# A change to a kernel

A Trainium2 kernel in raw Bass. Each change is traced through the code before it is run; then its result is given, and at the end why.

## The inputs

From the reference program:

~~~python
D_MODEL = 1024
BATCH = 1
SEQ = 256
DEPTH = 2
GRID_W = 64
CTX_LEN = 256
D_MIX = D_MODEL
CONF_W = D_MIX // 4
SCONV_W = D_MIX // 4
LRU_W = D_MIX // 2
MIX_HEAD_DIM = 64
MIX_HEADS = D_MIX // MIX_HEAD_DIM
CONF_K = 31
SCONV_K = 3
LRU_CONV_K = 4
CONF_PAD = ((CONF_K - 1) // 2, (CONF_K - 1) // 2)
SCONV_PAD = ((SCONV_K - 1) // 2, (SCONV_K - 1) // 2)
LRU_PAD = (LRU_CONV_K // 2, LRU_CONV_K - 1 - LRU_CONV_K // 2)
LRU_HEAD_DIM = 64
LRU_HEADS = LRU_W // LRU_HEAD_DIM
LRU_C = 8.0
D_FF = ((8 * D_MODEL // 3 + 127) // 128) * 128
N_EXPERTS = 8
TOP_K = 2
N_DENSE = (DEPTH + 1) // 2
N_MOE = DEPTH // 2
EPS = 1e-6
SPLITS = (CONF_W, 2 * CONF_W, 2 * CONF_W + SCONV_W, 2 * CONF_W + 2 * SCONV_W,
          2 * CONF_W + 3 * SCONV_W, 2 * CONF_W + 3 * SCONV_W + LRU_W)
W_IN_COLS = 2 * CONF_W + 3 * SCONV_W + 2 * LRU_W
C_X_START = SPLITS[4]
C_X_END = SPLITS[5]
kernel_name = 'hybrid_conformer_shortconv_rglru_moe_dit'
~~~

The reference program's inputs, by name, type and shape:

~~~text
x: float32 [1, 256, 1024]
c: float32 [1, 1024]
ctx: float32 [1, 256, 1024]
c_ctx: float32 [1024]
w_mod: float32 [2, 1024, 6144]
b_mod: float32 [2, 6144]
g_norm1: float32 [2, 1024]
g_norm2: float32 [2, 1024]
w_in: float32 [2, 1024, 2304]
conf_w: float32 [2, 31, 256]
conf_b: float32 [2, 256]
conf_ln_g: float32 [2, 256]
conf_ln_b: float32 [2, 256]
sconv_w: float32 [2, 3, 256]
lru_conv_w: float32 [2, 4, 512]
lru_conv_b: float32 [2, 512]
lru_wa: float32 [2, 2, 8, 64, 64]
lru_ba: float32 [2, 2, 512]
lru_wx: float32 [2, 2, 8, 64, 64]
lru_bx: float32 [2, 2, 512]
lru_lam: float32 [2, 2, 512]
g_mix: float32 [2, 1024]
w_out: float32 [2, 1024, 1024]
ffn_w1: float32 [1, 1024, 2816]
ffn_w3: float32 [1, 1024, 2816]
ffn_w2: float32 [1, 2816, 1024]
router_w: float32 [1, 1024, 8]
router_b: float32 [1, 8]
moe_w1: float32 [1, 8, 1024, 2816]
moe_w3: float32 [1, 8, 1024, 2816]
moe_w2: float32 [1, 8, 2816, 1024]
g_final: float32 [1024]
~~~

## The kernel

This version passes the check below. Parts that the changes do not touch are left out, as marked.

~~~python
import concourse.bass as bass
from concourse import mybir
from contextlib import ExitStack
F32 = mybir.dt.float32
F32R = mybir.dt.float32r
I32 = mybir.dt.int32
U32 = mybir.dt.uint32
ALU = mybir.AluOpType
ACT = mybir.ActivationFunctionType
AXX = mybir.AxisListType.X
P = 128
D = 1024
KD = D // P
NC = 256
NX = 256
T = NC + NX
# ... lines 17 to 19 left out
KF = DFF // P
KG = KF // 2
# ... lines 22 to 38 left out
CW = 2048
RAW = 5
SPL = 3
WIN_ORDER = [0, 1, 4, 3, 2, 5, 6, 7, 8]
# ... lines 43 to 51 stand in the diff
GATHER = UP + 4
UPC = [(m, 2 * q, 2, 1024 * g, 1024) for g in range(2) for m in range(2) for q in range(4)]
# ... lines 54 to 79 left out
def table(parts):
    row, out = 0, []
    for name, rows in parts:
# ... lines 83 to 86 left out
TABLES, COLS = [], 0
# ... lines 88 to 113 left out
SPLIT = [("w_in", 0, c) for c in WIN_ORDER] + [("w_out", 0, c) for c in range(NWOUT)]
for _g in range(2):
    SPLIT += [("up", _g, i) for i in range(KG)] + [("down", _g, d) for d in range(KD)]
# ... lines 117 to 131 stand in the diff
    return chunks
CHUNKS = schedule()
POS = {c: n for n, c in enumerate(CHUNKS)}
def width(c):
    return KG * P if c[0] == "down" else CW
def program(nc, a, out, known, marks):
    def at(*name):
        return known[name] if known else 1
    ctx = ExitStack()
    with ctx:
        def sem(name):
            return ctx.enter_context(nc.semaphore(name))
        cursor = [-(-nc.sbuf_base // 64) * 64]
        def sb(name, shape, dt=F32):
            size = 4
            for s in shape[1:]:
                size *= s
            t = nc.alloc_sbuf_tensor_at(name, shape, dt, offset=cursor[0])
            cursor[0] += -(-size // 32) * 32
            return t
        ident = sb("ident", [P, P])
        ones_d = sb("ones_d", [P, P])
        ones_h = sb("ones_h", [P, KD, HEADS])
# ... lines 155 to 163 stand in the diff
        clp = sb("clp", [P, 16])
        cln = sb("cln", [P, 16])
        xT = sb("xT", [P, KD, T])
        raw = sb("raw", [P, RAW, CW])
        w_hi = sb("w_hi", [P, SPL, CW], F32R)
        w_lo = sb("w_lo", [P, SPL, CW], F32R)
        gates_at = cursor[0]
        G = sb("G", [P, 16, P])
        raw_x = nc.alloc_sbuf_tensor_at("raw_x", [P, CW], F32, offset=cursor[0])
# ... lines 173 to 178 stand in the diff
        h_lo = sb("h_lo", [P, KD, T], F32R)
        rest = cursor[0]
        cxp = sb("cxp", [P, 4, 2, 260])
        xc = sb("xc", [P, 4, T])
# ... lines 183 to 188 left out
        cursor[0] = area
# ... lines 190 to 193 left out
        cursor[0] = rest
        rows_sb = sb("rows_sb", [P, 4, P])
        cursor[0] = rest
        f_hi = sb("f_hi", [P, KG, T], F32R)
        f_lo = sb("f_lo", [P, KG, T], F32R)
        cursor[0] = area
# ... lines 200 to 249 left out
        cursor[0] = gates_at
        one = sb("one", [1, P])
        before = sb("before", [P, P])
# ... lines 253 to 261 left out
        cursor[0] = area
# ... lines 263 to 266 left out
        cursor[0] = area
# ... lines 268 to 270 left out
        bank = [ctx.enter_context(nc.psum_tensor(f"bank{i}", [P, 512], F32)) for i in range(8)]
        MOD, STAT = bank[6], bank[7]
        pe_done, act_done, dve_done, pool_done = sem("pe_done"), sem("act_done"), sem("dve_done"), sem("pool_done")
        table_in, gate_in, rout_in, stored = sem("table_in"), sem("gate_in"), sem("rout_in"), sem("stored")
        raw_in = [sem(f"raw_in{s}") for s in range(RAW)]
# ... lines 276 to 280 left out
        arrived, level = {}, [0] * RAW
# ... lines 282 to 298 left out
        def colv(name, i, n=1):
            return PT[:, COL[name] + i:COL[name] + i + n]
# ... lines 301 to 308 left out
        def grid(ap, s):
            return ap if s == 0 else ap.rearrange("p (r w) -> p r w", r=ROWS)
# ... lines 311 to 317 stand in the diff
                return a["w_out"][l].rearrange("(k p) c -> p k c", p=P)[:, :, 256 * c[2]:256 * c[2] + 256]
            if c[0] == "down":
                w = a["ffn_w2"][0].rearrange("(k p) c -> p k c", p=P)
                return w[:, KG * l:KG * l + KG, P * c[2]:P * c[2] + P]
            return (a["ctx"] if l == 0 else a["x"])[0].rearrange("(t p) c -> p t c", p=P)
        pe_n, act_n, dve_n, pool_n = (Count(marks) for _ in range(4))
        fpe_n, fact_n, fdve_n = (Count(marks) for _ in range(3))
        xpe_n, xact_n, xdve_n = (Count(marks) for _ in range(3))
# ... lines 326 to 335 stand in the diff
            if c[0] == "w_in":
                return dve_done, at("evac", ORD[c])
            if c[0] == "w_out":
                return dve_done, at("xT", "w_out", c[1], 2 * c[2] + 1)
            if c[0] == "up":
                return dve_done, at("hid", c[1], c[2])
            return dve_done, at("xT", "down", c[1], c[2])
# ... lines 343 to 357 left out
        def _(sp):
            def load(c):
                n = POS[c]
                slot = raw[:, n % RAW, :]
                if n >= RAW:
                    sp.wait_ge(free_sem(CHUNKS[n - RAW]), at(*free_name(CHUNKS[n - RAW])))
                if c[0] == "up":
                    dst = slot.rearrange("p (k w c) -> p k w c", k=KD, w=2)
                    f = P * (KG * c[1] + c[2])
                    for w, name in enumerate(("ffn_w1", "ffn_w3")):
# ... lines 368 to 374 stand in the diff
                for w, name in enumerate(("lru_wa", "lru_wx")):
                    for d in range(2):
                        src = a[name][l, d].rearrange("(t u) i j -> u i t j", u=2)
                        for u in range(2):
# ... lines 379 to 396 stand in the diff
                load(c)
            def expert_chunk(e, j, slot, landed):
                if j < UP:
                    m, k0, nk, c0, nc_ = UPC[j]
                    src = a[("moe_w1", "moe_w3")[m]][0].rearrange("e (k p) c -> (e k) p c", p=P)
                    src = src[bass.ds(e * KD + k0, nk), :, c0:c0 + nc_]
                    sp.dma_start(slot.rearrange("p (k c) -> p k c", k=nk), src.rearrange("k p c -> p k c"))\
                      .then_inc(landed[E_SLOT[j]], 16)
                else:
                    src = a["moe_w2"][0].rearrange("e (k p) c -> (e k) p c", p=P)
                    src = src[bass.ds(e * KF + 2 * (j - UP), 2), :, :]
# ... lines 408 to 410 left out
            last = {E_SLOT[j]: j for j in range(PER_EXPERT)}
# ... lines 412 to 467 left out
            sp.wait_ge(fin_dve, at("fin_out"))
            sp.dma_start(out[0].rearrange("(t p) c -> p t c", p=P), fo[:, :, :]).then_inc(stored, 16)
            sp.wait_ge(stored, 16)
        @block.gpsimd
        def _(pool):
            def own():
                if pool_n.n:
                    pool.wait_ge(pool_done, pool_n.n)
            for m, v in ((ident, 0.0), (ones_d, 1.0 / D), (eps, EPS)):
                own()
                nc.gpsimd.memset(m[:, :], v).then_inc(pool_done, pool_n())
            own()
            nc.gpsimd.affine_select(out=ident[:, :], in_=ident[:, :], compare_op=ALU.not_equal, fill=1.0, base=0,
# ... lines 481 to 491 stand in the diff
            flat = ones_h[:, :, :].rearrange("p k h -> p (k h)")
            for h in range(2):
                own()
                nc.gpsimd.memset(flat[64 * h:64 * h + 64, h:h + (HEADS + 2) * (KD - 1) + 1:HEADS + 2], 1.0 / 64)\
                    .then_inc(pool_done, pool_n())
            own()
            nc.gpsimd.memset(G[:, :, :], 0.0).then_inc(pool_done, pool_n("G_zero"))
            for l in range(2):
                pool.wait_ge(pe_done, at("tables") if l == 0 else at("mm", ORD[("down", 1, KD - 1)]))
                own()
                nc.gpsimd.memset(vp[:, :, :], 0.0).then_inc(pool_done, pool_n())
                own()
                nc.gpsimd.memset(sp_[:, :, :], 0.0).then_inc(pool_done, pool_n())
                own()
                nc.gpsimd.memset(cxp[:, :, :, :], 0.0).then_inc(pool_done, pool_n("padded", l))
# ... lines 507 to 565 left out
        def _(pe):
            def mm(dst, lhsT, rhs, first, last):
                return nc.tensor.matmul(dst, lhsT, rhs, start=first, stop=last)
# ... lines 569 to 572 left out
            pe.wait_ge(table_in, 16 * sum(len(parts) for parts, _, _ in TABLES))
            pe.wait_ge(pool_done, at("ident"))
            for n, (_, rows, _) in enumerate(TABLES):
                i = nc.tensor.transpose(STAT[:, P * n:P * n + rows], rows_sb[0:rows, n, :], ident[0:rows, 0:rows])
            i.then_inc(pe_done, pe_n("tables"))
            for s in range(2):
                pe.wait_ge(raw_in[s], 16)
            for d in range(KD):
                if d >= 6:
                    pe.wait_ge(dve_done, at("xT", "in", d - 6))
                for s in range(2):
                    for t in range(2):
# ... lines 585 to 620 stand in the diff
                    pe.wait_ge(act_done, at("sq", l, w, d))
                    mm(STAT[:, ts], ones_d[:, :], sq[:, d % 2, ts], d == 0, d == KD - 1)\
                        .then_inc(pe_done, pe_n("ms", l, w, d))
            def take(c):
                s = ORD[c]
                pe.wait_ge(dve_done, at("lo", s))
                if s >= 3:
                    pe.wait_ge(*evacuated(SPLIT[s - 3]))
                return (w_hi[:, s % SPL, :], w_lo[:, s % SPL, :]), bank[2 * (s % 3):2 * (s % 3) + 2]
            def project(c, ts, ready):
# ... lines 631 to 638 left out
                i.then_inc(pe_done, pe_n("mm", ORD[c]))
            for l in range(2):
                ts = slice(lo[l], T)
# ... lines 642 to 671 stand in the diff
                        i.then_inc(pe_done, pe_n("conf_mean", l))
                    if q == 5:
                        pe.wait_ge(dve_done, at("conf_c", l, 1))
                        for v in range(2):
# ... lines 676 to 687 stand in the diff
                for i8 in range(KD):
                    if i8 >= 4:
                        pe.wait_ge(dve_done, at("y_n", l, i8 - 4))
                    mm(bank[2 + i8 % 4][:, ts], spread[:, i8, :], rs[0:HEADS, ts], True, True)\
                        .then_inc(pe_done, pe_n("head_f", l, i8))
# ... lines 693 to 697 left out
                for g in range(2):
                    for i11 in range(KG):
                        c = ("up", g, i11)
                        w, banks = take(c)
                        for k in range(KD):
                            if g == 0 and i11 == 0:
                                pe.wait_ge(dve_done, at("h_lo", 0, 2, k))
                            for v in range(2):
                                o = 256 * k + P * v
# ... lines 707 to 713 stand in the diff
                        for k in range(KG):
                            if d == 0:
                                pe.wait_ge(dve_done, at("f_lo", g, k))
# ... lines 717 to 723 stand in the diff
                for k in range(KD):
                    pe.wait_ge(act_done, at("h", k))
                    mm(MOD[:, LOGIT + NE * t:LOGIT + NE * t + NE], hT[:, k, P * t:P * t + P], rw[:, k, :], k == 0, False)
                i = mm(MOD[:, LOGIT + NE * t:LOGIT + NE * t + NE], one[:, :], rb[:, :], False, True)
            i.then_inc(pe_done, pe_n("logits"))
            pe.wait_ge(*evacuated(("w_out", 1, NWOUT - 1)))
            for t in range(2):
# ... lines 731 to 733 left out
                i.then_inc(pe_done, pe_n("ht", t))
# ... lines 735 to 742 left out
            def gather(name, part, b):
                src = (ht_hi, ht_lo)[part]
# ... lines 745 to 759 left out
            def x_mm(j):
                slot = raw[:, E_SLOT[j], :]
# ... lines 762 to 788 left out
            def turn_bank_free(j, de, ae, sd, sa, top, s):
# ... lines 790 to 793 left out
                _, kind, n = max(u for u in users if u[0] < j)
# ... lines 795 to 829 left out
            def s_mm(j, n, first):
                sd, sa = n * Ksd, n * Ksa
                slot = s_raw(j)
# ... lines 833 to 869 left out
            def expert(turn_no, top=False, s=True):
                de, ae = turn_no * Kd, turn_no * Ka
                sd, sa = (turn_no * Ksd, turn_no * Ksa) if s else (0, 0)
                first, second = top, isinstance(turn_no, int) and turn_no == 1
# ... lines 874 to 879 left out
                def up(j):
# ... lines 881 to 901 left out
                def down(j):
# ... lines 903 to 1003 left out
        def _(act):
# ... lines 1005 to 1014 left out
            def squares(l, w, ts, ready):
                for d in range(KD):
                    act.wait_ge(dve_done, at("xT", *ready, d))
                    if d >= 2:
                        act.wait_ge(pe_done, at("ms", l, w, d - 2))
                    nc.scalar.activation(sq[:, d % 2, ts], xT[:, d, ts], ACT.Square)\
                        .then_inc(act_done, act_n("sq", l, w, d))
                act.wait_ge(pe_done, at("ms", l, w, KD - 1))
                nc.scalar.activation(rs[:, ts], STAT[:, ts], ACT.Sqrt, bias=eps[:, :])\
                    .then_inc(act_done, act_n("sd", l, w))
            def h_high(l, w, which, dst, name):
                for d in range(KD):
                    act.wait_ge(dve_done, at("t", l, w, d))
                    for s in which:
                        shift = modT[:, l, 8 * (0 if w == 1 else 3) + d, s:s + 1]
                        ap = dst[:, d, tok(s)] if name == "h_hi" else dst[:, d, :]
                        i = nc.scalar.activation(ap, tb[:, d % 2, tok(s)], ACT.Identity, bias=shift)
# ... lines 1032 to 1044 stand in the diff
                if l == 0:
# ... lines 1046 to 1051 stand in the diff
                    act.wait_ge(pe_done, at("mm", s))
                    hi(s + SPL)
                    for t in range(2):
                        last = ("evac", s) if t else ()
# ... lines 1056 to 1068 left out
                        elif c in (7, 8):
                            act.wait_ge(dve_done, at("xc", l, 3))
# ... lines 1071 to 1075 left out
                        i.then_inc(act_done, act_n(*last))
                def gates(d, t):
                    q = 4 * d + t
                    act.wait_ge(pe_done, at("gate", l, q))
                    if d == 1:
# ... lines 1081 to 1087 stand in the diff
                                         bias=colv("lru_bx", 8 * l + q)).then_inc(act_done, act_n("gate_read", l, q))
                    act.wait_ge(act_done, act_n.n - 1)
                    k = 8 * l + q
                    nc.scalar.activation(la[:, t, :], lr[:, t, :], ACT.Exp, scale=cln[:, k:k + 1],
                                         bias=cln[:, k:k + 1]).then_inc(act_done, act_n())
                    nc.scalar.activation(lr[:, t, :], lr[:, t, :], ACT.Tanh, scale=clp[:, k:k + 1],
                                         bias=clp[:, k:k + 1]).then_inc(act_done, act_n())
                    act.wait_ge(act_done, act_n.n - 1)
                    nc.scalar.activation(lm[:, t, :], la[:, t, :], ACT.Square).then_inc(act_done, act_n("a2", l, q))
                act.wait_ge(dve_done, at("clp"))
# ... lines 1098 to 1217 left out
            def expert(turn_no, top=False, s=True):
# ... lines 1219 to 1227 left out
                for j in range(PER_EXPERT):
                    n = j + SPL
                    act.wait_ge(pe_done, at("e_mm", j) + pp)
                    if j == PER_EXPERT - 1:
                        act.wait_ge(dve_done, at("e_slot_w") + de)
                        for half in range(2):
                            nc.scalar.activation(y_hi[:, 512 * half:512 * half + 512], bank[2 + half][:, :], ACT.Copy,
                                                 scale=slot_w[:, :]).then_inc(act_done, act_n("e_y_hi", half))
# ... lines 1236 to 1283 left out
        def _(dve):
            V = nc.vector
            def own(back=0):
                dve.wait_ge(dve_done, dve_n.n - back)
            def low(s):
                if s >= len(SPLIT):
                    return
                n = width(SPLIT[s])
                dve.wait_ge(act_done, at("hi", s))
                V.tensor_tensor(w_lo[:, s % SPL, 0:n], raw[:, POS[SPLIT[s]] % RAW, 0:n],
                                w_hi[:, s % SPL, 0:n].bitcast(F32), ALU.subtract).then_inc(dve_done, dve_n("lo", s))
# ... lines 1295 to 1298 left out
            def normed(l, w, which, low_part):
# ... lines 1300 to 1317 left out
                for d in range(KD):
                    if d + 1 < KD:
                        t_of(d + 1)
                    if low_part:
# ... lines 1322 to 1335 stand in the diff
                for s in range(2):
                    V.scalar_tensor_tensor(amp[:, l, w - 1, :, s], modT[:, l, j:j + 8, s], 1.0,
                                           colv(f"g_norm{w}", 8 * l, 8), ALU.add, ALU.mult)\
                        .then_inc(dve_done, dve_n())
            dve.wait_ge(pe_done, at("tables"))
# ... lines 1341 to 1396 stand in the diff
                            return
                        for t in range(2):
                            w = colv("conf_w", 62 * l + 2 * k + t)
                            for s in st:
                                out_v, in_v = grid(y[:, t, tok(s)], s), padded_v(t, s, k)
                                own(2 * len(st) - 1)
                                if k == 0:
                                    i = V.tensor_scalar(out_v, in_v, w, colv("conf_b", 2 * l + t), ALU.mult, ALU.add)
                                else:
                                    i = V.scalar_tensor_tensor(out_v, in_v, w, out_v, ALU.mult, ALU.add)
                                i.then_inc(dve_done, dve_n(*(("conf_u", l) if (k, t, s) == (CONF_K - 1, 1, 1) else ())))
                taps = iter(range(CONF_K))
# ... lines 1409 to 1419 stand in the diff
                        dve.wait_ge(pool_done, at("padded", l))
                        dve.wait_ge(act_done, at("evac", s0))
                        for t in range(2):
                            for s in st:
                                V.scalar_tensor_tensor(padded_v(t, s, CONF_PAD) if s else vp[:, t, CONF_PAD:CONF_PAD + NC],
                                                       grid(sq[:, t, tok(s)], s), 1.0, grid(tb[:, t, tok(s)], s),
                                                       ALU.add, ALU.mult).then_inc(dve_done, dve_n())
# ... lines 1427 to 1430 left out
                    elif c == 3:
                        dve.wait_ge(act_done, at("evac", ORD[("w_in", l, 4)]))
# ... lines 1433 to 1455 left out
                    elif c == 6:
                        dve.wait_ge(act_done, at("evac", s0))
                        for k in range(LRU_K):
                            for t in range(4):
# ... lines 1460 to 1468 left out
                                i.then_inc(dve_done, dve_n(*(("xc", l, t) if k == LRU_K - 1 else ())))
                for d in range(2):
# ... lines 1471 to 1482 left out
                    if d == 0:
                        dve.wait_ge(pe_done, at("conf_mean", l))
# ... lines 1485 to 1490 stand in the diff
                            V.reciprocal(rs[:, ts], rs[:, ts]).then_inc(dve_done, dve_n())
                            own()
# ... lines 1493 to 1502 left out
                        for s in range(2):
                            V.tensor_tensor_scan(lr[:, t, tok(s)][:, ::-1], la[:, t, tok(s)][:, ::-1],
                                                 li[:, t, tok(s)][:, ::-1], lr[:, t, 0:1] if s else 0.0,
                                                 ALU.mult, ALU.add).then_inc(dve_done, dve_n())
# ... lines 1507 to 1511 left out
                        y_v = y[:, 4 + t, ts].rearrange("p (s w) -> p s w", w=256)
                        if t == 0:
# ... lines 1514 to 1520 stand in the diff
                for i8 in range(KD):
# ... lines 1522 to 1527 left out
                for c in range(NWOUT):
                    s0 = ORD[("w_out", l, c)]
                    dve.wait_ge(pe_done, at("mm", s0))
                    for t in range(2):
                        d = 2 * c + t
                        for s in st:
# ... lines 1534 to 1536 left out
                            i.then_inc(dve_done, dve_n(*(("xT", "w_out", l, d) if s == 1 else ())))
                    low(s0 + SPL)
                own()
                if l == 1:
# ... lines 1541 to 1553 stand in the diff
                        V.tensor_tensor(sq[:, i11 % 2, :], tb[:, i11 % 2, :], bank[2 * (s0 % 3) + 1][:, :], ALU.mult)\
                            .then_inc(dve_done, dve_n("hid", g, i11))
                        dve.wait_ge(act_done, at("f_hi", g, i11))
                        V.tensor_tensor(f_lo[:, i11, :], sq[:, i11 % 2, :], f_hi[:, i11, :].bitcast(F32),
                                        ALU.subtract).then_inc(dve_done, dve_n("f_lo", g, i11))
# ... lines 1559 to 1565 stand in the diff
                                                       modT[:, 0, 40 + d, s:s + 1], xT[:, d, tok(s)],
                                                       ALU.mult, ALU.add)
                            i.then_inc(dve_done, dve_n(*(("xT", "down", g, d) if s == 1 else ())))
                        low(s0 + SPL)
# ... lines 1570 to 1843 left out
~~~

## The check

Each version is built for the chip and then run in the instruction-level simulator with its race detector on. The run must end, and the outputs must be finite and agree with the reference within bounds. A version can fail by a data race, a semaphore race, a deadlock, NaN or inf, wrong values, a read of memory that it has not written, or a refusal by the build. The simulator fills memory that was never written with NaN and refuses most reads of bytes that still belong to an earlier tile.

## Change 1, to the kernel above

~~~diff
--- before.py
+++ after.py
@@ -43,9 +43,11 @@
 NWIN, NWOUT = 9, 4
 UP, DOWN = 2 * KF // 2, KF // 2
 PER_EXPERT = UP + DOWN
-NORM1 = 8
 GROUPS = 4
 MOD_W = 32
+MOD_K = 4
+START_MODS = [(0, 0), (0, 1)]
+MIX_MODS = {0: ([(0, 2), (0, 3), (0, 4)], [(0, 5), (1, 0)], [(1, 1)]), 1: ([(1, 2), (1, 3)], [(1, 4), (1, 5)], [])}
 RING = 3
 E_SLOT = [j % RING for j in range(PER_EXPERT)]
 AHEAD = 3
@@ -117,15 +119,11 @@
 SPLIT += [("w_in", 1, c) for c in WIN_ORDER] + [("w_out", 1, c) for c in range(NWOUT)]
 ORD = {c: n for n, c in enumerate(SPLIT)}
 def mods_after(c):
-    if c[0] == "w_in" and c[1] == 0:
-        n = WIN_ORDER.index(c[2])
-        return [(0, j) for j in range(NORM1 + 2 * n, min(NORM1 + 2 * n + 2, 24))]
-    if c[0] in ("up", "down"):
-        j = ORD[c] - ORD[("up", 0, 0)]
-        return [(1, j)] if j < 24 else []
+    if c[0] == "w_in" and c[2] == WIN_ORDER[-1]:
+        return [(l, q, kq) for batch in MIX_MODS[c[1]] for l, q in batch for kq in range(MOD_K)]
     return []
 def schedule():
-    chunks = [("x", 0), ("x", 1)] + [("mod", 0, j) for j in range(NORM1)] + SPLIT[:SPL]
+    chunks = [("x", 0), ("x", 1)] + [("mod", l, q, kq) for l, q in START_MODS for kq in range(MOD_K)] + SPLIT[:SPL]
     for n, c in enumerate(SPLIT):
         chunks += SPLIT[n + SPL:n + SPL + 1]
         chunks += [("mod",) + m for m in mods_after(c)]
@@ -155,9 +153,8 @@
         eps = sb("eps", [P, 1])
         PT = sb("PT", [P, COLS])
         cc = sb("cc", [P, KD, MOD_W])
-        fold = sb("fold", [P, 2])
+        fold = sb("fold", [P, 2 * GROUPS])
         modT = sb("modT", [P, 2, 48, 2])
-        lt = nc.alloc_sbuf_tensor_at("lt", [P, 4, 16], F32, offset=cursor[0])
         gs_s = nc.alloc_sbuf_tensor_at("gs_s", [P, 512], F32, offset=cursor[0])
         mrow = sb("mrow", [P, 2, 256])
         amp = sb("amp", [P, 2, 2, KD, 2])
@@ -173,6 +170,7 @@
         tb = sb("tb", [P, 2, T])
         sq = sb("sq", [P, 2, T])
         hid_s = nc.alloc_sbuf_tensor_at("hid_s", [P, 512], F32, offset=cursor[0])
+        lt = nc.alloc_sbuf_tensor_at("lt", [P, 4, 16], F32, offset=cursor[0])
         rs = sb("rs", [P, T])
         area = cursor[0]
         h_hi = sb("h_hi", [P, KD, T], F32R)
@@ -311,7 +309,8 @@
         def weights(c):
             l = c[1]
             if c[0] == "mod":
-                return a["w_mod"][l].rearrange("(k p) c -> p k c", p=P)[:, :, 256 * c[2]:256 * c[2] + 256]
+                w = a["w_mod"][l].rearrange("(k p) c -> p k c", p=P)
+                return w[:, 2 * c[3]:2 * c[3] + 2, D * c[2]:D * c[2] + D]
             if c[0] == "w_in":
                 return a["w_in"][l].rearrange("(k p) c -> p k c", p=P)[:, :, 256 * c[2]:256 * c[2] + 256]
             if c[0] == "w_out":
@@ -326,10 +325,13 @@
         spe_n, sact_n, sdve_n = (Count(marks) for _ in range(3))
         LOGIT, RANK = 256, 288
         BACK = (5, 6, 2, 3)
-        def mod_rows(l, j):
-            if l == 0 and j < NORM1:
-                return bank[j % 6][:, 0:256]
-            return STAT[:, 0:256] if j % 2 else MOD[:, 256:512]
+        def mod_rows(l, q):
+            b, half = {(0, 0): (4, 0), (0, 1): (5, 0), (0, 2): (4, 0), (0, 3): (4, 1), (0, 4): (5, 0), (0, 5): (5, 1),
+                       (1, 0): (4, 0), (1, 1): (5, 0), (1, 2): (4, 0), (1, 3): (4, 1), (1, 4): (5, 0),
+                       (1, 5): (5, 1)}[l, q]
+            return bank[b][:, 256 * half:256 * half + 256]
+        def mod_slot(l, q):
+            return (6 * l + q) % 2
         def evacuated(c):
             if c[0] == "w_in" and c[2] != 3:
                 return act_done, at("evac", ORD[c])
@@ -368,7 +370,7 @@
                         src = a[name][0].rearrange("(k p) c -> p k c", p=P)[:, :, f:f + P]
                         sp.dma_start(dst[:, :, w, :], src).then_inc(raw_in[n % RAW], 16)
                 else:
-                    k = {"x": 2, "down": KG}.get(c[0], KD)
+                    k = {"x": 2, "mod": 2, "down": KG}.get(c[0], KD)
                     dst = slot[:, 0:width(c)].rearrange("p (k c) -> p k c", k=k)
                     sp.dma_start(dst, weights(c)).then_inc(raw_in[n % RAW], 16)
             def gate_weights(l):
@@ -379,18 +381,12 @@
                             half = slice(64 * u, 64 * u + 64)
                             sp.dma_start(G[half, 8 * d + 4 * w:8 * d + 4 * w + 4, half], src[u])\
                               .then_inc(gate_in, 16)
-            for n, (parts, _, _) in enumerate(TABLES):
-                for name, row, rows in parts:
-                    src = a[name]
-                    dims = " ".join(f"a{i}" for i in range(len(src.shape)))
-                    flat = src.rearrange(f"{dims} -> ({dims})") if len(src.shape) > 1 else src
-                    sp.dma_start(rows_sb[row:row + rows, n, :], flat.rearrange("(r c) -> r c", c=P))\
-                      .then_inc(table_in, 16)
-            for c in CHUNKS[:2 + NORM1]:
+            first = 2 + MOD_K * len(START_MODS)
+            for c in CHUNKS[:first]:
                 load(c)
             sp.wait_ge(pool_done, at("G_zero"))
             gate_weights(0)
-            for c in CHUNKS[2 + NORM1:]:
+            for c in CHUNKS[first:]:
                 if c == ("up", 0, 5):
                     sp.wait_ge(pe_done, at("gate", 0, 7))
                     gate_weights(1)
@@ -481,11 +477,8 @@
                                     pattern=[[-1, P]], channel_multiplier=1).then_inc(pool_done, pool_n("ident"))
             own()
             nc.gpsimd.memset(cc[:, :, :], 0.0).then_inc(pool_done, pool_n("cc_zero"))
-            nc.gpsimd.tensor_tensor(fold[:, :], ident[:, 0:2], ident[:, MOD_W:MOD_W + 2], ALU.add)\
-                .then_inc(pool_done, pool_n())
-            for g in range(2, GROUPS):
-                own()
-                nc.gpsimd.tensor_tensor(fold[:, :], fold[:, :], ident[:, MOD_W * g:MOD_W * g + 2], ALU.add)\
+            for g in range(GROUPS):
+                nc.gpsimd.tensor_copy(fold[:, 2 * g:2 * g + 2], ident[:, MOD_W * g:MOD_W * g + 2])\
                     .then_inc(pool_done, pool_n(*(("fold",) if g == GROUPS - 1 else ())))
             own()
             nc.gpsimd.memset(ones_h[:, :, :], 0.0).then_inc(pool_done, pool_n())
@@ -585,36 +578,26 @@
                         i = nc.tensor.transpose(bank[d % 6][:, P * (2 * s + t):P * (2 * s + t) + P],
                                                 raw[:, s, D * t + P * d:D * t + P * d + P], ident[:, :])
                 i.then_inc(pe_done, pe_n("xt", d))
-            rows_left = []
-            def columns():
-                while rows_left:
-                    l, j = rows_left.pop(0)
-                    pe.wait_ge(dve_done, at("mod_row", l, j))
-                    if (l, j) == (0, 0):
-                        pe.wait_ge(pool_done, at("fold"))
-                    for t in range(2):
-                        o = 96 * l + 2 * (2 * j + t)
-                        i = mm(MOD[:, o:o + 2], mrow[:, j % 2, P * t:P * t + P], fold[:, :], True, True)
-                    i.then_inc(pe_done, pe_n("mod_col", l, j))
-            def modulation(l, j):
-                c = ("mod", l, j)
-                slot = POS[c] % RAW
-                if j == 0 and l == 0:
-                    pe.wait_ge(act_done, at("cc"))
-                    pe.wait_ge(dve_done, at("xT", "in", KD - 1))
-                pe.wait_ge(raw_in[slot], arrived[c])
-                rows = mod_rows(l, j)
-                for k in range(KD):
-                    g = MOD_W * (k % GROUPS)
-                    i = mm(rows[g:g + MOD_W, :], cc[:, k, :], raw[:, slot, 256 * k:256 * k + 256],
-                           k < GROUPS, k >= KD - GROUPS)
-                i.then_inc(pe_done, pe_n("used", *c))
-                rows_left.append((l, j))
-            def modulations(c):
-                if mods_after(c):
-                    columns()
-                for m in mods_after(c):
-                    modulation(*m)
+            def columns(l, q):
+                pe.wait_ge(dve_done, at("mod_row", l, q))
+                if (l, q) == START_MODS[0]:
+                    pe.wait_ge(pool_done, at("fold"))
+                for t in range(2):
+                    o = 96 * l + 16 * q + 8 * t
+                    i = mm(MOD[:, o:o + 8], mrow[:, mod_slot(l, q), P * t:P * t + P], fold[:, :], True, True)
+                i.then_inc(pe_done, pe_n("mod_col", l, q))
+            def modulation(l, q):
+                rows = mod_rows(l, q)
+                for kq in range(MOD_K):
+                    c = ("mod", l, q, kq)
+                    slot = POS[c] % RAW
+                    pe.wait_ge(raw_in[slot], arrived[c])
+                    for kk in range(2):
+                        for g in range(GROUPS):
+                            o = D * kk + 256 * g
+                            i = mm(rows[MOD_W * g:MOD_W * g + MOD_W, :], cc[:, 2 * kq + kk, :], raw[:, slot, o:o + 256],
+                                   kq == kk == 0, kq == MOD_K - 1 and kk == 1)
+                    i.then_inc(pe_done, pe_n("used", *c))
             def mean_square(l, w, ts, previous):
                 previous()
                 for d in range(KD):
@@ -642,30 +625,30 @@
                 mean_square(l, 1, slice(0, T), lambda: pe.wait_ge(dve_done, at("PT")) if l == 0 else
                             pe.wait_ge(act_done, at("sd", 0, 2)))
                 if l == 0:
-                    for j in range(NORM1):
-                        modulation(0, j)
-                        if j >= 1:
-                            last = rows_left.pop()
-                            columns()
-                            rows_left.append(last)
-                columns()
+                    pe.wait_ge(act_done, at("cc"))
+                    pe.wait_ge(dve_done, at("xT", "in", KD - 1))
+                    for m in START_MODS:
+                        modulation(*m)
+                    for m in START_MODS:
+                        columns(*m)
                 for n, c in enumerate(WIN_ORDER):
                     project(("w_in", l, c), slice(0, T) if c in (5, 6) else ts, ("h_lo", l, 1) if n == 0 else None)
-                    modulations(("w_in", l, c))
-                columns()
                 pe.wait_ge(gate_in, 8 * 16 * (l + 1))
                 for q in range(8):
                     d, t = q // 4, q % 4
                     if q < 4:
                         pe.wait_ge(dve_done, at("xc", l, t))
-                    if q < 3:
+                    if q < 2:
                         pe.wait_ge(*evacuated(("w_in", l, WIN_ORDER[6 + q])))
                     else:
-                        pe.wait_ge(act_done, at("gate_read", l, q - 3))
+                        pe.wait_ge(act_done, at("gate_read", l, q - 2))
                     for w in range(2):
-                        i = mm(bank[2 * (q % 3) + w][:, :], G[:, 8 * d + 4 * w + t, :], xc[:, t, :], True, True)
+                        i = mm(bank[2 * (q % 2) + w][:, :], G[:, 8 * d + 4 * w + t, :], xc[:, t, :], True, True)
                     i.then_inc(pe_done, pe_n("gate", l, q))
                     if q == 3:
+                        pe.wait_ge(*evacuated(("w_in", l, WIN_ORDER[-1])))
+                        for m in MIX_MODS[l][0]:
+                            modulation(*m)
                         pe.wait_ge(dve_done, at("conf_u", l))
                         for v in range(2):
                             i = mm(STAT[:, ts], ones_d[:, :], y[:, v, ts], v == 0, v == 1)
@@ -676,12 +659,22 @@
                             pe.wait_ge(act_done, at("conf_sq", l, v))
                             i = mm(STAT[:, ts], ones_d[:, :], sq[:, v, ts], v == 0, v == 1)
                         i.then_inc(pe_done, pe_n("conf_var", l))
+                columns(*MIX_MODS[l][0][0])
+                columns(*MIX_MODS[l][0][1])
+                for m in MIX_MODS[l][1]:
+                    modulation(*m)
+                for m in (MIX_MODS[l][0] + MIX_MODS[l][1])[2:4]:
+                    columns(*m)
+                for m in MIX_MODS[l][2]:
+                    modulation(*m)
                 for i8 in range(KD):
                     pe.wait_ge(act_done, at("head_sq", l, i8))
                     if i8 == 0:
                         pe.wait_ge(act_done, at("conf_sd", l))
                     mm(STAT[0:HEADS, ts], ones_h[:, i8, :], sq[:, i8 % 2, ts], i8 == 0, i8 == KD - 1)\
                         .then_inc(pe_done, pe_n("head_ms", l, i8))
+                for m in (MIX_MODS[l][0] + MIX_MODS[l][1] + MIX_MODS[l][2])[4:]:
+                    columns(*m)
                 pe.wait_ge(dve_done, at("head_r", l))
                 pe.wait_ge(act_done, at("gate_read", l, 7))
                 pe.wait_ge(pool_done, at("spread", l))
@@ -707,7 +700,6 @@
                                 i = split_mm(banks[v][:, :], (w[0][:, o:o + P], w[1][:, o:o + P]),
                                              (h_hi[:, k, :], h_lo[:, k, :]), k == 0, k == KD - 1)
                         i.then_inc(pe_done, pe_n("mm", ORD[c]))
-                        modulations(c)
                     for d in range(KD):
                         c = ("down", g, d)
                         w, banks = take(c)
@@ -717,7 +709,6 @@
                             i = split_mm(banks[0][:, :], (w[0][:, P * k:P * k + P], w[1][:, P * k:P * k + P]),
                                          (f_hi[:, k, :], f_lo[:, k, :]), k == 0, k == KG - 1)
                         i.then_inc(pe_done, pe_n("mm", ORD[c]))
-                        modulations(c)
             pe.wait_ge(rout_in, 32)
             pe.wait_ge(pool_done, at("routing"))
             for t in range(2):
@@ -1032,13 +1023,18 @@
                         if s != which[-1]:
                             i.then_inc(act_done, act_n())
                     i.then_inc(act_done, act_n(*((name, l, w, d) if name == "h_hi" else (name, d))))
+            for n, (parts, _, _) in enumerate(TABLES):
+                for name, row, rows in parts:
+                    src = a[name]
+                    dims = " ".join(f"a{i}" for i in range(len(src.shape)))
+                    flat = src.rearrange(f"{dims} -> ({dims})") if len(src.shape) > 1 else src
+                    act.dma_start(rows_sb[row:row + rows, n, :], flat.rearrange("(r c) -> r c", c=P))\
+                       .then_inc(table_in, 16)
             act.wait_ge(dve_done, at("PT"))
             act.wait_ge(pool_done, at("cc_zero"))
             for s, name in enumerate(("c_ctx", "c")):
                 i = nc.scalar.activation(cc[:, :, s], colv(name, 0, KD), ACT.Silu)
                 i.then_inc(act_done, act_n(*(("cc",) if s else ())))
-            act.wait_ge(dve_done, at("lam_abs"))
-            nc.scalar.activation(lt[:, 0, :], lt[:, 0, :], ACT.Exp, scale=-1.0).then_inc(act_done, act_n("lam_exp"))
             for l in range(2):
                 ts = slice(lo[l], T)
                 squares(l, 1, slice(0, T), ("in",) if l == 0 else ("down", 1))
@@ -1046,6 +1042,10 @@
                     for s in range(SPL):
                         hi(s)
                 h_high(l, 1, (0, 1), h_hi, "h_hi")
+                if l == 0:
+                    act.wait_ge(dve_done, at("lam_abs"))
+                    nc.scalar.activation(lt[:, 0, :], lt[:, 0, :], ACT.Exp, scale=-1.0)\
+                        .then_inc(act_done, act_n("lam_exp"))
                 for n, c in enumerate(WIN_ORDER):
                     s = ORD[("w_in", l, c)]
                     b = bank[2 * (s % 3):2 * (s % 3) + 2]
@@ -1081,7 +1081,7 @@
                         act.wait_ge(dve_done, at("scan", l, 0, t))
                     else:
                         act.wait_ge(pe_done, at("mm", ORD[("w_in", l, WIN_ORDER[-1])]))
-                    b = bank[2 * (q % 3):2 * (q % 3) + 2]
+                    b = bank[2 * (q % 2):2 * (q % 2) + 2]
                     nc.scalar.activation(lr[:, t, :], b[0][:, :], ACT.Tanh, scale=0.5,
                                          bias=colv("lru_ba", 8 * l + q)).then_inc(act_done, act_n())
                     nc.scalar.activation(li[:, t, :], b[1][:, :], ACT.Tanh, scale=0.5,
@@ -1322,14 +1322,20 @@
                         lo_of(d)
                     if (l, w) == (0, 1) and d in (0, 2):
                         low(1 + d // 2)
-            def mod_row(l, j):
-                dve.wait_ge(pe_done, at("used", "mod", l, j))
-                V.tensor_copy(mrow[:, j % 2, :], mod_rows(l, j)).then_inc(dve_done, dve_n("mod_row", l, j))
-            def modulated(l, j0, j1):
-                dve.wait_ge(pe_done, at("mod_col", l, 23 if l else j1 // 2 - 1))
-                for s in range(2):
-                    V.tensor_tensor(modT[:, l, j0:j1, s], MOD[:, 96 * l + s + 2 * j0:96 * l + 2 * j1:2],
-                                    colv("b_mod", 48 * l + j0, j1 - j0), ALU.add).then_inc(dve_done, dve_n())
+            def mod_row(l, q):
+                i = 6 * l + q
+                if i >= 2:
+                    dve.wait_ge(pe_done, at("mod_col", (i - 2) // 6, (i - 2) % 6))
+                dve.wait_ge(pe_done, at("used", "mod", l, q, MOD_K - 1))
+                V.tensor_copy(mrow[:, mod_slot(l, q), :], mod_rows(l, q)).then_inc(dve_done, dve_n("mod_row", l, q))
+            def modulated(l, q0, q1):
+                dve.wait_ge(pe_done, at("mod_col", l, q1 - 1))
+                for q in range(q0, q1):
+                    v = MOD[:, 96 * l + 16 * q:96 * l + 16 * q + 16].rearrange("p (t g s) -> p g t s", t=2, s=2)
+                    for s in range(2):
+                        V.tensor_tensor(modT[:, l, 8 * q:8 * q + 8, s].rearrange("p (g t) -> p g t", t=2), v[:, :, :, s],
+                                        colv("b_mod", 48 * l + 8 * q, 8).rearrange("p (g t) -> p g t", t=2), ALU.add)\
+                            .then_inc(dve_done, dve_n())
             def amplitude(l, w):
                 j = 8 * (1 if w == 1 else 4)
                 own()
@@ -1341,56 +1347,58 @@
             for n, (_, rows, col) in enumerate(TABLES):
                 i = V.tensor_copy(PT[:, col:col + rows], STAT[:, P * n:P * n + rows])
                 i.then_inc(dve_done, dve_n(*(("PT",) if n == 3 else ())))
-            own()
-            lam = colv("lru_lam", 0, 16)
-            V.tensor_scalar(lt[:, 1, :], lam, -1.0, None, ALU.mult).then_inc(dve_done, dve_n())
-            own()
-            V.tensor_tensor(lt[:, 0, :], lam, lt[:, 1, :], ALU.max).then_inc(dve_done, dve_n("lam_abs"))
-            for name, n in (("conf_w", 124), ("lru_ba", 16), ("lru_bx", 16)):
-                V.tensor_scalar(colv(name, 0, n), colv(name, 0, n), 0.5, None, ALU.mult).then_inc(dve_done, dve_n())
             for d in range(KD):
                 dve.wait_ge(pe_done, at("xt", d))
                 V.tensor_copy(xT[:, d, :], bank[d % 6][:, :]).then_inc(dve_done, dve_n("xT", "in", d))
-            dve.wait_ge(act_done, at("lam_exp"))
-            V.tensor_scalar(lt[:, 2, :], lt[:, 0, :], 2.0, None, ALU.add).then_inc(dve_done, dve_n())
-            own()
-            V.reciprocal(lt[:, 2, :], lt[:, 2, :]).then_inc(dve_done, dve_n())
-            own()
-            V.tensor_tensor(lt[:, 0, :], lt[:, 0, :], lt[:, 2, :], ALU.mult).then_inc(dve_done, dve_n())
-            own()
-            V.tensor_tensor(lt[:, 2, :], lt[:, 0, :], lt[:, 0, :], ALU.mult).then_inc(dve_done, dve_n())
-            own()
-            V.tensor_scalar(lt[:, 3, :], lt[:, 2, :], 1.0 / 15, 1.0 / 13, ALU.mult, ALU.add).then_inc(dve_done, dve_n())
-            for k in (11, 9, 7, 5, 3, 1):
-                own()
-                V.tensor_tensor(lt[:, 3, :], lt[:, 3, :], lt[:, 2, :], ALU.mult).then_inc(dve_done, dve_n())
-                own()
-                V.tensor_scalar(lt[:, 3, :], lt[:, 3, :], 1.0 / k, None, ALU.add).then_inc(dve_done, dve_n())
-            own()
-            V.scalar_tensor_tensor(lt[:, 3, :], lt[:, 3, :], 2.0, lt[:, 0, :], ALU.mult, ALU.mult)\
-                .then_inc(dve_done, dve_n())
-            own()
-            V.scalar_tensor_tensor(lt[:, 3, :], lt[:, 1, :], 0.0, lt[:, 3, :], ALU.max, ALU.add)\
-                .then_inc(dve_done, dve_n())
-            own()
-            V.tensor_scalar(clp[:, :], lt[:, 3, :], 4.0, None, ALU.mult).then_inc(dve_done, dve_n())
-            V.tensor_scalar(cln[:, :], lt[:, 3, :], -4.0, None, ALU.mult).then_inc(dve_done, dve_n("clp"))
+            def decay_rates():
+                dve.wait_ge(act_done, at("lam_exp"))
+                V.tensor_scalar(lt[:, 2, :], lt[:, 0, :], 2.0, None, ALU.add).then_inc(dve_done, dve_n())
+                own()
+                V.reciprocal(lt[:, 2, :], lt[:, 2, :]).then_inc(dve_done, dve_n())
+                own()
+                V.tensor_tensor(lt[:, 0, :], lt[:, 0, :], lt[:, 2, :], ALU.mult).then_inc(dve_done, dve_n())
+                own()
+                V.tensor_tensor(lt[:, 2, :], lt[:, 0, :], lt[:, 0, :], ALU.mult).then_inc(dve_done, dve_n())
+                own()
+                V.tensor_scalar(lt[:, 3, :], lt[:, 2, :], 1.0 / 15, 1.0 / 13, ALU.mult, ALU.add).then_inc(dve_done, dve_n())
+                for k in (11, 9, 7, 5, 3, 1):
+                    own()
+                    V.tensor_tensor(lt[:, 3, :], lt[:, 3, :], lt[:, 2, :], ALU.mult).then_inc(dve_done, dve_n())
+                    own()
+                    V.tensor_scalar(lt[:, 3, :], lt[:, 3, :], 1.0 / k, None, ALU.add).then_inc(dve_done, dve_n())
+                own()
+                V.scalar_tensor_tensor(lt[:, 3, :], lt[:, 3, :], 2.0, lt[:, 0, :], ALU.mult, ALU.mult)\
+                    .then_inc(dve_done, dve_n())
+                own()
+                V.scalar_tensor_tensor(lt[:, 3, :], lt[:, 1, :], 0.0, lt[:, 3, :], ALU.max, ALU.add)\
+                    .then_inc(dve_done, dve_n())
+                own()
+                V.tensor_scalar(clp[:, :], lt[:, 3, :], 4.0, None, ALU.mult).then_inc(dve_done, dve_n())
+                V.tensor_scalar(cln[:, :], lt[:, 3, :], -4.0, None, ALU.mult).then_inc(dve_done, dve_n("clp"))
+            def halved():
+                own()
+                lam = colv("lru_lam", 0, 16)
+                V.tensor_scalar(lt[:, 1, :], lam, -1.0, None, ALU.mult).then_inc(dve_done, dve_n())
+                own()
+                V.tensor_tensor(lt[:, 0, :], lam, lt[:, 1, :], ALU.max).then_inc(dve_done, dve_n("lam_abs"))
+                for name, n in (("conf_w", 124), ("lru_ba", 16), ("lru_bx", 16)):
+                    V.tensor_scalar(colv(name, 0, n), colv(name, 0, n), 0.5, None, ALU.mult).then_inc(dve_done, dve_n())
             inverse_rms(0, 1)
-            own()
-            for j in range(NORM1):
-                if j == NORM1 - 1:
-                    low(0)
-                mod_row(0, j)
-            modulated(0, 0, 16)
+            for q in START_MODS:
+                mod_row(*q)
+            low(0)
+            modulated(0, 0, 2)
             amplitude(0, 1)
             for l in range(2):
                 ts = slice(lo[l], T)
                 st = streams[l]
                 if l == 1:
                     inverse_rms(1, 1)
-                    modulated(1, 0, 16)
+                    modulated(1, 0, 2)
                     amplitude(1, 1)
                 normed(l, 1, (0, 1), True)
+                if l == 0:
+                    halved()
                 def conf_taps(n):
                     for k in [next(taps, None) for _ in range(n)]:
                         if k is None:
@@ -1409,11 +1417,10 @@
                 for n, c in enumerate(WIN_ORDER):
                     s0 = ORD[("w_in", l, c)]
                     b = bank[2 * (s0 % 3):2 * (s0 % 3) + 2]
-                    if n >= 1:
-                        for m in mods_after(("w_in", l, WIN_ORDER[n - 1])):
-                            mod_row(*m)
                     dve.wait_ge(pe_done, at("mm", s0))
                     low(s0 + SPL)
+                    if l == n == 0:
+                        decay_rates()
                     if c in (7, 8):
                         conf_taps(4)
                     if c == 1:
@@ -1485,6 +1492,8 @@
                         for t in range(2):
                             V.scalar_tensor_tensor(y[:, t, ts], STAT[:, ts], -D / 256, y[:, t, ts], ALU.mult, ALU.add)\
                                 .then_inc(dve_done, dve_n("conf_c", l, t))
+                        for m in MIX_MODS[l][0][:2]:
+                            mod_row(*m)
                     for t in range(4):
                         if (d, t) == (1, 2):
                             dve.wait_ge(act_done, at("conf_sd", l))
@@ -1514,7 +1523,14 @@
                             dve.wait_ge(act_done, at("evac", ORD[("w_in", l, 8)]))
                         V.tensor_tensor(y_v, y_v, g_v, ALU.mult)\
                             .then_inc(dve_done, dve_n("y", l, t))
-                modulated(l, 16, 48)
+                        if t == 1:
+                            two = (MIX_MODS[l][0] + MIX_MODS[l][1])[2:4]
+                            dve.wait_ge(pe_done, at("used", "mod", *two[1], MOD_K - 1))
+                            for m in two:
+                                mod_row(*m)
+                modulated(l, 2, 6)
+                for m in (MIX_MODS[l][0] + MIX_MODS[l][1] + MIX_MODS[l][2])[4:]:
+                    mod_row(*m)
                 amplitude(l, 2)
                 dve.wait_ge(act_done, at("head_sd", l))
                 V.reciprocal(rs[0:HEADS, ts], rs[0:HEADS, ts]).then_inc(dve_done, dve_n("head_r", l))
@@ -1541,13 +1557,9 @@
                     break
                 inverse_rms(0, 2)
                 normed(0, 2, (0, 1), True)
-                def mod_rows_before(c):
-                    for m in mods_after(SPLIT[ORD[c] - 1]):
-                        mod_row(*m)
                 for g in range(2):
                     for i11 in range(KG):
                         s0 = ORD[("up", g, i11)]
-                        mod_rows_before(("up", g, i11))
                         dve.wait_ge(act_done, at("silu", g, i11))
                         if i11 >= 2:
                             dve.wait_ge(dve_done, at("f_lo", g, i11 - 2))
@@ -1559,7 +1571,6 @@
                         low(s0 + SPL)
                     for d in range(KD):
                         s0 = ORD[("down", g, d)]
-                        mod_rows_before(("down", g, d))
                         dve.wait_ge(pe_done, at("mm", s0))
                         for s in range(2):
                             i = V.scalar_tensor_tensor(xT[:, d, tok(s)], bank[2 * (s0 % 3)][:, tok(s)],
~~~

### Trace

1. The diff, in order.
- Constants: modulation becomes 12 units (l,q), four quarter chunks each. START_MODS has two; MIX_MODS distributes ten.
- `mods_after`/`schedule`: 8 chunks open the list; the rest follow the last w_in chunk.
- SBUF: `fold` [P,8]; `lt` moves from the address of `mrow` to that of `rs`.
- `weights`, `load`: a mod chunk is two k-slices by 1024 columns.
- `mod_rows`: banks 4 and 5, in halves; `mod_slot` picks an `mrow` half.
- SP: table DMAs leave for ACT. Pool: `fold` by copies.
- PE: new `columns`/`modulation`; gates use banks 0-3; mods run among gates and head statistics.
- ACT: table DMAs, later `lam_exp`, gate banks.
- DVE: new `mod_row`, `modulated`; `decay_rates`, `halved` deferred; mod rows placed in the mixer; feed-forward ones removed.

2. Ring arithmetic. The old count was 2 + 48 + SPLIT; the new one is 2 + 12*4 + SPLIT, also 48. The first block is 2+8 = 10 chunks as before. A mod source `[p, 2, 1024]` fits `k=2`, 2048 columns = CW. KF = 22, KG = 11, so SPLIT has 13+38+13 = 64 entries and `ORD[("w_in",1,0)]` = 51.

3. Are the products right? First trip kq=0, kk=0: for each g, `cc[:, 0, :]` (M=32) times columns 256g..256g+255 lands on partitions 32g..32g+31, start true. Middle trip kq=2, kk=1 uses `cc[:, 5, :]`, the right k slice. The last, kq=3, kk=1, stops. All 128 rows are written. The Trainium skill limits a start's clearing to the bank and the quadrants written, so the four groups are independent. The second half of bank 4 starts after the first half's unit finished; only bits clear, not data.

4. Column layout. `fold[:, 2g+s]` is ident column 32g+s, so `columns` writes MOD[c, 96l+16q+8t+2g+s] = row 32g+s, column 128t+c: feature chunk 8q+2g+t. `modulated` views 16 values as (t g s) and stores to (g t) = 2g+t, with `b_mod` alike. Each has one PSUM input with fp32 output to SBUF, which is legal for VectorE. Highest MOD column: 96+80+16 = 192, below LOGIT 256.

5. Pool: the first `tensor_copy` of `ident` has no `own()` directly before it. The `own()` ahead of the `cc` memset waits for the count including "ident"; the copies need nothing newer and write disjoint columns. PE waits for "fold" before the first `columns`. Closed.

6. Start phase. Unit (0,0) takes bank 4 and (0,1) bank 5, after `at("xT","in",KD-1)`, so the input transposes there are evacuated. `mod_row(0,0)` reads bank 4 while PE is in bank 5: different banks. Both `columns` wait for their `mod_row`, so w_in s=2 in banks 4/5 comes after both reads. `low(0)` needs hi(0): its chunk n=10 reuses chunk 5's slot, a start mod that PE uses without any wait on hi. No cycle there.

7. `lt` is now the first 64 columns of `rs`. Is a live value overwritten? `normed(0,1)` reads `rs` on DVE; then `halved()` begins with `own()`, so these reads are over. ACT writes `lt[:,0]` after "lam_abs"; `decay_rates` waits "lam_exp". The next writer of `rs` is conf_sd, behind conf_var, behind conf_c on DVE, which follows `decay_rates`. ACT's `lam_exp` comes after `h_high(0,1)`, which does not need `halved`; DVE's `normed` is fed by that same `h_high`. No cycle. `lru_ba` and `lru_bx` are halved before "clp", for which ACT waits before the gates; `conf_w` before `conf_taps`. Closed.

8. PT is read in `modulated` with an `own()` gone. The wait on mod_col(0,1) goes back to PE's wait on mod_row(0,1) and, earlier, on "PT"; the read is ordered. `amplitude` has its own `own()`, also covering `rs` for `normed`.

9. Gate banks. w_in order indices 6, 7, 8 are s=6,7,8 (or 57,58,59): banks 0/1, 2/3, 4/5 in both layers. q=0 and q=1 wait for indices 6 and 7; q=2 takes banks 0/1 after gate_read 0; q=7 takes 2/3 after gate_read 5. ACT's `q % 2` matches. At q=3 the mods wait for `evacuated(... WIN_ORDER[-1])` before banks 4/5.

10. Bank races among mixer mods, layer 0. At q=3 PE writes (0,2),(0,3) to bank 4 and (0,4) to bank 5, then conf_mean. Does `mod_row(0,2)` read bank 4 while (0,3) is written? It sits after DVE's wait on "conf_mean", issued after all three units; the Trainium skill says matmuls complete in program order. (0,5) shares bank 5 with (0,4): DVE waits used (0,5,3) before reading either. (1,0) overwrites bank 4 only after `columns(0,3)`, so after mod_row(0,3). (1,1) overwrites bank 5 after `columns(0,5)`. Then head_f takes banks 2-5 after the last `columns`. Layer 1: (1,2),(1,3) in bank 4 and (1,4),(1,5) in 5, same order, with empty tail lists. Closed.

11. `mrow` slots. mod_row(0,4), i=4, waits mod_col(0,2); (1,0), i=6, waits (0,4); (1,1) waits (0,5); (1,2), i=8, waits (1,0). Each needed `columns` precedes on PE without needing the waiting row.

12. MOD: can `columns` write while `modulated` reads? `modulated(0,2,6)` precedes mod_row(1,0), and columns(1,0) waits for that row. `modulated(1,0,2)` runs before layer 1's next columns. VectorE is FIFO by the Trainium skill, so the count covers the reads.

13. Deadlock. DVE stops after t=1 for used (0,5,3). PE must pass gate 7, which needs gate_read 5, which needs scan(0,0..1), done in d=0. conf_var needs conf_sq and conf_c, both earlier. The printed lines do not show how d=0 leaves the t body before `y_v`; the single mark ("y", l, t) indicates that only d=1 reaches it. SP: the first mixer mod comes after w_out 2, so mod chunks reuse slots of w_in 7, 8 and w_out 0-2. `low(9)`, `low(10)`, `low(11)` run at w_in indices 6, 7, 8, before the gates. Later mods reuse earlier mods, freed per chunk by `pe_n("used", *c)`. w_out 3 waits for (1,0)/(1,1) chunks, used before the w_out projections. No cycle.

14. Table DMAs on ACT precede its wait on "PT", so PE's `table_in` total is met; the total wait covers the shared semaphore. Feed-forward removal takes its waits and its use of STAT together; STAT's remaining readers (sd, conf_sd) still gate the next writes.

15. The free-name lines and the experts' first waits on raw slots are left out. The last five chunks are now four (1,5) quarters and w_out 3, instead of w_in 8 and w_out 0-3. Whether the expert loads name chunks generically cannot be seen.

16. Forecast: no fault follows from the printed lines. The riskiest new access is `mod_row(0,4)` in bank 5 beside unit (0,5); it is closed by `dve.wait_ge(pe_done, at("used", "mod", *two[1], MOD_K - 1))`. The remaining doubt lies in the unprinted ring and expert lines. A pass is expected.

Verdict before the run: it passes the check (chance of passing: 83 in 100).

### Result

The version passed the check. It also gave the right result on a Trainium2 chip.

## Why change 1 passed

A near version failed with a data race:

~~~text
PsumBankConflict: PSUM bank conflict (core 0): DVE READ(bank4) and the earlier PE WRITE(bank4) both use PSUM bank 4, partitions 0-31, and nothing orders them: the earlier instruction is PE instruction #81 and engine DVE is only synchronized with PE instructions through #76.
Prior Instruction I-2472 :  PE Matmult out=[dt.float32@bank4_set+256:[[512, 32], [1, 256]]] in=[dt.float32@raw_63_set+3072:[[10240, 128], [1, 256]], dt.float32@cc_54_set+32:[[256, 128], [1, 32]]] start_tensor_calc=False stop_tensor_calc=False tile_size=(128, 32) tile_position=(0, 0) 
[cut]
~~~

From that version to this one:

~~~diff
--- before.py
+++ after.py
@@ -327,6 +327,6 @@
         BACK = (5, 6, 2, 3)
         def mod_rows(l, q):
-            b, half = {(0, 0): (4, 0), (0, 1): (4, 1), (0, 2): (4, 0), (0, 3): (4, 1), (0, 4): (5, 0), (0, 5): (5, 1),
-                       (1, 0): (4, 0), (1, 1): (6, 1), (1, 2): (4, 0), (1, 3): (4, 1), (1, 4): (5, 0),
+            b, half = {(0, 0): (4, 0), (0, 1): (5, 0), (0, 2): (4, 0), (0, 3): (4, 1), (0, 4): (5, 0), (0, 5): (5, 1),
+                       (1, 0): (4, 0), (1, 1): (5, 0), (1, 2): (4, 0), (1, 3): (4, 1), (1, 4): (5, 0),
                        (1, 5): (5, 1)}[l, q]
             return bank[b][:, 256 * half:256 * half + 256]
@@ -1525,9 +1525,11 @@
                             .then_inc(dve_done, dve_n("y", l, t))
                         if t == 1:
-                            for m in (MIX_MODS[l][0] + MIX_MODS[l][1])[2:4]:
+                            two = (MIX_MODS[l][0] + MIX_MODS[l][1])[2:4]
+                            dve.wait_ge(pe_done, at("used", "mod", *two[1], MOD_K - 1))
+                            for m in two:
                                 mod_row(*m)
+                modulated(l, 2, 6)
                 for m in (MIX_MODS[l][0] + MIX_MODS[l][1] + MIX_MODS[l][2])[4:]:
                     mod_row(*m)
-                modulated(l, 2, 6)
                 amplitude(l, 2)
                 dve.wait_ge(act_done, at("head_sd", l))
~~~

The easiest place to break was the opening pair of modulation units. PE runs `for m in START_MODS: modulation(*m)` with no wait on DVE between unit (0,0) and unit (0,1). DVE starts `mod_row(0, 0)` as soon as `at("used", "mod", l, q, MOD_K - 1)` is met for (0,0), so it reads while PE writes (0,1). The entries `(0, 0): (4, 0), (0, 1): (5, 0)` keep the two in different banks.

The near version had `(0, 1): (4, 1)`. Its message shows a PE write at `bank4_set+256`, half 1, against a DVE read of bank 4. By the printed code, 4 table transposes, 32 input transposes, 8 mean-square matmuls and 32 matmuls of (0,0) make 76. That is the count through which DVE was synchronized. #81 is then the fifth matmul of (0,1): kq=0, kk=1, g=0. `cc_54_set+32` and raw slot 1 (chunk 6) agree. The reading instruction is cut from the message; it is likely the copy in `mod_row(0, 0)`.

The deciding rule is on the PSUM skill page and in the message: two engines must be ordered per bank and 32-partition quadrant, and disjoint columns do not help. The other same-bank pairs of the mixer are read only after both units are complete.

The trace in hindsight. The forecast was right. Step 6 decided it: "`mod_row(0,0)` reads bank 4 while PE is in bank 5: different banks." Step 10 closes the mixer pairs.

Step 4, "Highest MOD column: 96+80+16 = 192": the highest column is 191, and 192 is the exclusive end. Step 13, "w_out 3 waits for (1,0)/(1,1) chunks": w_out 3 of layer 0 is chunk 46 and waits for chunk 41 alone, which is (1,0) with kq=3. Step 14, "STAT's remaining readers (sd, conf_sd)": the list is too short, since the printed DVE line marked "conf_c" also reads `STAT[:, ts]`; PE waits for `at("conf_c", l, 1)` before it writes STAT again for conf_var.

Step 13 inferred from a mark how d=0 leaves the loop, and step 15 left the expert loads open. The pass settles both for this run. Step 16 put the greatest risk at `mod_row(0,4)`; the message shown instead struck the opening pair, and although the near version lacked the step-16 wait too, that message does not show what its absence alone would do.

To carry over. When a change assigns successive PE outputs to PSUM banks, check whether the reader of one output waits only for that output. If so, the output PE writes meanwhile must be in another bank or another 32-partition quadrant, unless the write and the read are ordered, because another half of the same bank and partitions still conflicts.
